# A change to a kernel

A Trainium2 kernel in raw Bass. Each change is traced through the code before it is run; then its result is given, and at the end why.

## The inputs

From the reference program:

~~~python
D_MODEL = 1024
BATCH = 1
SEQ = 4096
DEPTH = 2
N_A_LAYERS = DEPTH // 2
N_B_LAYERS = DEPTH - N_A_LAYERS
POOL_WINDOWS = (2, 4, 8, 16)
N_POOL_GROUPS = len(POOL_WINDOWS)
POOL_GROUP = D_MODEL // N_POOL_GROUPS
MAX_POOL = max(POOL_WINDOWS)
HEAD_DIM = 64
N_Q_HEADS = D_MODEL // HEAD_DIM
N_KV_HEADS = 4
Q_PER_KV = N_Q_HEADS // N_KV_HEADS
WINDOW = 128
BLOCK = 128
ROPE_THETA = 10000.0
N_GROUPS = 4
EXPERTS_PER_GROUP = 8
N_EXPERTS = N_GROUPS * EXPERTS_PER_GROUP
TOP_K_IN_GROUP = 2
D_EXPERT = 512
PLE_DIM = 256
EPS = 1e-6
kernel_name = 'yoco_pool_swa_sink_hier_moe_ple'
_drawn_inputs = setup_inputs
def setup_inputs(seed: int = 0) -> dict:
    key = jax.random.key(seed)
    ks = jax.random.split(key, 32)
    f32 = jnp.float32
    def nrm(k, shape, scale):
        return jax.random.normal(k, shape, f32) * scale
    D = D_MODEL
    QD = N_Q_HEADS * HEAD_DIM
    KD = N_KV_HEADS * HEAD_DIM
    positions = (jnp.arange(SEQ, dtype=jnp.int32)[None, :]
                 + jax.random.randint(ks[2], (BATCH, 1), 0, 1024, dtype=jnp.int32))
    return {
        'x': nrm(ks[0], (BATCH, SEQ, D), 1.0),
        'p': nrm(ks[1], (DEPTH, BATCH, SEQ, PLE_DIM), 1.0),
        'positions': positions,
        'g_mix': 1.0 + nrm(ks[3], (DEPTH, D), 0.05),
        'g_ffn': 1.0 + nrm(ks[4], (DEPTH, D), 0.05),
        'pool_w': nrm(ks[5], (N_A_LAYERS, N_POOL_GROUPS, POOL_GROUP, POOL_GROUP), POOL_GROUP ** -0.5),
        'pool_scale': 1.0 + nrm(ks[6], (N_A_LAYERS, D), 0.1),
        'g_kv': 1.0 + nrm(ks[7], (D,), 0.05),
        'w_k': nrm(ks[8], (D, KD), D ** -0.5),
        'w_v': nrm(ks[9], (D, KD), D ** -0.5),
        'w_q': nrm(ks[10], (N_B_LAYERS, D, QD), D ** -0.5),
        'w_o': nrm(ks[11], (N_B_LAYERS, QD, D), QD ** -0.5),
        'sinks': nrm(ks[12], (N_B_LAYERS, N_Q_HEADS), 0.5),
        'w_group_router': nrm(ks[13], (DEPTH, D, N_GROUPS), D ** -0.5),
        'b_group_router': nrm(ks[14], (DEPTH, N_GROUPS), 0.01),
        'w_expert_router': nrm(ks[15], (DEPTH, D, N_EXPERTS), D ** -0.5),
        'b_expert_router': nrm(ks[16], (DEPTH, N_EXPERTS), 0.01),
        'w_exp_gate': nrm(ks[17], (DEPTH, N_EXPERTS, D, D_EXPERT), D ** -0.5),
        'w_exp_up': nrm(ks[18], (DEPTH, N_EXPERTS, D, D_EXPERT), D ** -0.5),
        'w_exp_down': nrm(ks[19], (DEPTH, N_EXPERTS, D_EXPERT, D), D_EXPERT ** -0.5),
        'g_ple': 1.0 + nrm(ks[20], (DEPTH, D), 0.05),
        'w_ple_gate': nrm(ks[21], (DEPTH, D, D), D ** -0.5),
        'w_ple_up': nrm(ks[22], (DEPTH, PLE_DIM, D), 0.5 * PLE_DIM ** -0.5),
        'g_final': 1.0 + nrm(ks[23], (D,), 0.05),
    }
def setup_inputs(seed=0):
    import zlib
    import numpy as np
    out = dict(_drawn_inputs(seed))
    spreads = {}
    factors = {'g_kv': 4.008,
     'sinks': 24.594,
     'b_group_router': 3.15,
     'b_expert_router': 2.951,
     'g_ple': 5.188}
    for name, (base, spread) in spreads.items():
        noise = np.random.default_rng([zlib.crc32(name.encode()), seed]).standard_normal(out[name].shape)
        drawn = base * np.exp(spread * noise) if base else spread * noise
        out[name] = __import__('jax').numpy.asarray(drawn.astype(out[name].dtype))
    for name, factor in factors.items():
        out[name] = (out[name] * factor).astype(out[name].dtype)
    return out
~~~

## The kernel

This version passes the check below. Parts that the changes do not touch are left out, as marked.

~~~python
from contextlib import ExitStack
import numpy as np
import concourse.bass as bass
from concourse import mybir
F32 = mybir.dt.float32
BF16 = mybir.dt.bfloat16
I32 = mybir.dt.int32
U32 = mybir.dt.uint32
ALU = mybir.AluOpType
ACT = mybir.ActivationFunctionType
AX_X = mybir.AxisListType.X
P = 128
D = 1024
T = 4096
NT = T // P
KD = D // P
WINDOWS = (2, 4, 8, 16)
POOL_GROUP = D // len(WINDOWS)
TAIL = max(WINDOWS)
HEAD = 64
# ... lines 21 to 23 left out
NGRP = 4
EPG = 8
NE = NGRP * EPG
NLOG = NGRP + NE
# ... lines 28 to 33 left out
MAX_TILES = 2 * NT + NE
# ... lines 35 to 48 left out
def wait(eng, sem, value):
    if isinstance(value, int) and value <= 0:
        return
    eng.wait_ge(sem, value)
def done(t, u, ring=2):
    return 16 * ((t - u) // ring + 1) if isinstance(t, int) else t * (16 // ring) + (16 - 16 // ring * u)
class Mem:
# ... lines 56 to 58 left out
    def sb(self, name, shape, dt=F32):
        return self.stack.enter_context(self.nc.sbuf_tensor(f"{self.tag}_{name}", shape, dt))
    def ps(self, name, shape, dt=F32):
        return self.stack.enter_context(self.nc.psum_tensor(f"{self.tag}_ps_{name}", shape, dt))
    def sem(self, name):
        return self.nc.alloc_semaphore(f"{self.tag}_{name}")
    def sems(self, names):
        return [self.sem(n) for n in names.split()]
# ... lines 67 to 151 left out
def pool_phase(nc, A, C):
    RING = 4
    with ExitStack() as stack:
# ... lines 155 to 167 left out
        hn = m.sb("hn", [P, D])
        hnT = m.sb("hnT", [P, KD, P])
# ... lines 170 to 176 left out
        ps_log = m.ps("log", [P, 512])
# ... lines 178 to 182 left out
        ssh_done, msh_done, rsh_done, hn_done, hi_done, lo_done, T_done, hnT_done, log_done, logits_done = m.sems(
# ... lines 184 to 274 left out
        def _(dve):
# ... lines 276 to 282 left out
            def step(s, r):
                if isinstance(s, int) and s == 0:
                    weights()
                if has(s - 1):
                    u = (r - 1) % 2
                    dve.wait_ge(mix_done, s)
                    wait(dve, h1_stored[u], done(s - 3, u) if has(s - 3) else 0)
# ... lines 290 to 297 left out
                if has(s - 1):
# ... lines 299 to 301 left out
                    dve.scalar_tensor_tensor(out=hn[:], in0=h1[u][:], scalar=rsh[:, 0:1], in1=g_ffn[:],
                                             op0=ALU.mult, op1=ALU.mult).then_inc(hn_done, 1)
# ... lines 304 to 308 left out
                if has(s - 1):
                    dve.wait_ge(hi_done, s)
                    dve.wait_ge(hn_done, s)
                    dve.tensor_tensor(hrow[u][:, D:2 * D], hn[:], hrow[u][:, 0:D], ALU.subtract).then_inc(lo_done, 1)
# ... lines 313 to 318 left out
        def _(pe):
            def step(s, r):
                if has(s):
# ... lines 322 to 325 left out
                    for k in range(KD):
                        g = k * P // POOL_GROUP
                        c = slice(k * P, (k + 1) * P)
                        if first:
                            mm = mm3(pe, ps_pool[:, k, :], here[:, 0, c], here[:, 1, c], C.band_first[:, 0, g, :],
# ... lines 331 to 334 left out
                        for part in (0, 1):
                            mm = pe.matmul(ps_pool[:, k, 0:TAIL], before[:, part, c], C.band_prev[:, g, :],
                                           start=False, stop=part == 1)
                    mm.then_inc(pool_done, 1)
                if has(s - 2):
                    pe.wait_ge(hnT_done, s - 1)
                    wait(pe, logits_done, s - 2)
                    for k in range(KD):
                        mm = pe.matmul(ps_log[:, 0:NLOG], hnT[:, k, :], w_router[:, k, :], start=k == 0, stop=k == KD - 1)
                    mm.then_inc(log_done, 1)
                if has(s):
# ... lines 346 to 349 left out
                    for k in range(KD):
                        g, kk = divmod(k, POOL_GROUP // P)
                        mm = pe.matmul(ps_mix[:, g * POOL_GROUP:(g + 1) * POOL_GROUP], pooled[:, k, :], wpool[:, k, :],
                                       start=kk == 0, stop=kk == POOL_GROUP // P - 1)
                    mm.then_inc(mix_done, 1)
                if has(s - 1):
                    pe.wait_ge(hn_done, s)
                    wait(pe, hnT_done, s - 1)
                    for k in range(KD):
                        mm = pe.transpose(ps_T[:, k, :], hn[:, k * P:(k + 1) * P], C.ident[:])
                    mm.then_inc(T_done, 1)
            steps(pe, step)
def route_phase(nc, C, layer):
    with ExitStack() as stack:
# ... lines 364 to 378 left out
        both = m.sb("both", [P, NT, NE])
# ... lines 380 to 389 left out
        last = m.sb("last", [P, 1])
# ... lines 391 to 403 left out
        ps_before = m.ps("before", [P, NT, NE])
# ... lines 405 to 407 left out
        s, e_in, e_out, ranked, summed, hot_done, token_done, listed, chunk_mm = m.sems(
# ... lines 409 to 417 left out
        def _(pe):
            pe.wait_ge(ranked, 1)
            for h in (0, 1):
                tt = slice(h * NT // 2, (h + 1) * NT // 2)
                pe.matmul(ps_before[:, tt, :], C.before[:], both[:, tt, :], start=True, stop=True)
                mm = pe.matmul(ps_total[:, tt, :], C.ones[:], both[:, tt, :], start=True, stop=True)
            mm.then_inc(summed, 1)
            pe.wait_ge(listed, 1)
            for c in range(3):
                mm = pe.matmul(ps_chunk[0:1, c, :], per_chunk[:, c:c + 1], C.ident[:], start=True, stop=True)
            mm.then_inc(chunk_mm, 1)
            for b in range(2 * NT // B):
                pe.wait_ge(hot_done, b + 1)
                for j in range(B):
                    mm = pe.matmul(ps_token[:, 0:2 * MAX_TILES], is_lo[b % 2][:, j, :],
                                   token[b % 2][:, j, :, :].rearrange("p a b -> p (a b)"),
                                   start=b == 0 and j == 0, stop=b == 2 * NT // B - 1 and j == B - 1)
                mm.then_inc(token_done, 1)
# ... lines 436 to 568 left out
def experts_phase(nc, A, C, layer):
    with ExitStack() as stack:
# ... lines 571 to 585 left out
        hi_done, pool_lo, dve_lo, token_done, token_seen, gathered, gather_seen, xT_turned, all_stored = m.sems(
            "hi_done pool_lo dve_lo token_done token_seen gathered gather_seen xT_turned all_stored")
        gate_mm, up_mm, silu_done, a_mul, a_done, down_mm, y_done, y_stored = m.sems(
# ... lines 589 to 655 left out
        def _(act):
            act.sem_inc(down_mm, DOWN_OPEN)
            def hi_part(q, u, c):
                act.wait_ge(raw_loaded[c], 16 * q + 16)
                act.activation(w_hi[u][:, c * WCHUNK:(c + 1) * WCHUNK], raw[:, c, :], ACT.Copy).then_inc(hi_done, 1)
# ... lines 661 to 736 left out
        def _(pe):
            width = pe.shape_register(0)
            def into_f(ps, u, part, f):
                out = ps[:, 0:CW].shape_from_register(width)
                for j in range(KD):
# ... lines 742 to 746 left out
                    mm = pe.matmul(out, lo, x_hi, start=False, stop=j == KD - 1)
                return mm
            def chunk(q, u, follows, refill):
# ... lines 750 to 764 left out
                with pe.Fori(0, table(pe, 3, q, 1, CT)) as j:
                    at = bass.ds(j * P, P)
                    for n in (0, 1):
                        pe.wait_ge(y_done, 2 * (first + j) + n - 1 + Y_OPEN)
                        for f in range(KF):
                            pe.wait_ge(a_done, KF * q + f + 1 + A_OPEN)
                            w = slice(2 * KD * F + f * D + n * 512, 2 * KD * F + f * D + (n + 1) * 512)
                            mm = mm3(pe, ps_y[n][:], aT[:, 0, f, at], aT[:, 1, f, at], w_hi[u][:, w], w_lo[u][:, w],
                                     f == 0, f == KF - 1)
                        mm.then_inc(down_mm, 1)
            chunks(pe, chunk)
def split_weights(nc, C, tag, gains, jobs):
    depth = 4
    with ExitStack() as stack:
# ... lines 779 to 782 left out
        gain_loaded, gain_done, hi_done, lo_done = m.sems("gain_loaded gain_done hi_done lo_done")
        block = stack.enter_context(nc.Block())
        @block.sync
        def _(sp):
# ... lines 787 to 789 left out
            for n, (sources, _, hi, _) in enumerate(jobs):
                wait(sp, lo_done, n - depth + 1)
                for parts, rows in sources:
                    sp.dma_start(raw[n % depth][parts, 0:hi.shape[1]], rows).then_inc(raw_loaded[n % depth], 16)
# ... lines 794 to 816 left out
def rotary_tables(nc, A, C, cos, sin):
# ... lines 818 to 826 left out
    with ExitStack() as stack:
# ... lines 828 to 832 left out
        loaded, step_done, ready = m.sems("loaded step_done ready")
# ... lines 834 to 864 left out
def combine_phase(nc, A, C, layer, out):
    qkv = layer == 0
    with ExitStack() as stack:
# ... lines 868 to 872 left out
        rows = lambda w, k: [(slice(0, P), w[k * P:(k + 1) * P, :])]
        jobs = [(rows(A["w_ple_gate"][layer], k), g_ple[:, k:k + 1], wg[:, 0, k, :], wg[:, 1, k, :]) for k in range(KD)]
        jobs += [(rows(A["w_ple_up"][layer], k), None, wu[:, 0, k, :], wu[:, 1, k, :]) for k in range(KPLE)]
        if qkv:
# ... lines 877 to 880 left out
            cos = m.sb("cos", [P, NT, HEAD // 2])
            sin = m.sb("sin", [P, NT, HEAD // 2])
            gains += [(A["g_mix"][1], HEAD ** -0.5, g_q[:]), (A["g_kv"], 1.0, g_kv[:])]
            jobs += [(rows(A["w_q"][0], k), g_q[:, k:k + 1], wq[:, 0, k, :], wq[:, 1, k, :]) for k in range(KD)]
            for w, at in (("w_k", 0), ("w_v", KVW)):
                jobs += [(rows(A[w], k), g_kv[:, k:k + 1], wkv[:, 0, k, at:at + KVW], wkv[:, 1, k, at:at + KVW])
# ... lines 887 to 914 left out
        if not qkv:
            ps_x = m.ps("x", [P, 2, KD, P], BF16)
            ps_p = m.ps("p", [P, 2, KPLE, P], BF16)
        ps = [m.ps(f"b{i}", [P, 512]) for i in range(5)]
        ps_gate, ps_up = (ps[0], ps[2]), (ps[1], ps[3])
        ps_q, ps_kv = (ps[4], ps[0]), ps[1]
        g_loaded = m.sem("g_loaded")
        h_ld, p_ld, y_ld, h3_st, o_st = ([m.sem(f"{n}{u}") for u in (0, 1)] for n in ("h_ld", "p_ld", "y_ld", "h3_st", "o_st"))
        slot_done, slot_seen, part_done, h2_done, ss2_done, ms2_done, rs2_done = m.sems("slot_done slot_seen part_done h2_done ss2_done ms2_done rs2_done")
        xh_done, xl_done, ph_done, pl_done, x_mm, xT_done, pT_done = m.sems("xh_done xl_done ph_done pl_done x_mm xT_done pT_done")
        x_turned, p_turned, turn_open = m.sems("x_turned p_turned turn_open")
        gate_mm, up_mm, th_done, mid_done, h3_done = m.sems("gate_mm up_mm th_done mid_done h3_done")
        ss3_done, ms3_done, rs3_done, x3h_done, x3l_done, x3_turned = m.sems("ss3_done ms3_done rs3_done x3h_done x3l_done x3_turned")
        q_mm, kv_mm, v_done, rot_mul, rot_add, o_done, q_st = m.sems("q_mm kv_mm v_done rot_mul rot_add o_done q_st")
# ... lines 929 to 947 left out
        def _(sp):
# ... lines 949 to 953 left out
            def step(s, u, load, head, mid_, tail):
# ... lines 955 to 985 left out
                if tail and qkv:
# ... lines 987 to 989 left out
                    sp.wait_ge(v_done, t + 1)
# ... lines 991 to 1004 left out
        def _(pool):
            def step(s, u, load, head, mid_, tail):
                if load:
                    t = s + 2
                    wait(pool, h2_done, t - 1)
                    at = slice(t, t + 1) if isinstance(t, int) else bass.ds(t, 1)
# ... lines 1011 to 1026 left out
        def _(act):
            def step(s, u, load, head, mid_, tail):
                v = 1 - u
                if head:
                    t = s + 1
                    act.wait_ge(p_ld[v], done(t, v))
                    wait(act, p_turned if qkv else x_mm, 16 * t if qkv else t)
                    act.activation(ph[:, 0, :], p_in[v][:], ACT.Copy).then_inc(ph_done, 1)
# ... lines 1035 to 1038 left out
                if head:
# ... lines 1040 to 1043 left out
                    act.activation(x[:, 0, :], h2[v][:], ACT.Copy, scale=rs2[:, 0:1]).then_inc(xh_done, 1)
                if mid_:
# ... lines 1046 to 1053 left out
                    if qkv:
                        act.wait_ge(rs3_done, s + 1)
                        wait(act, x3_turned, 16 * s)
                        act.activation(x3[:, 0, :], h3[u][:], ACT.Copy, scale=rs3[:, 0:1]).then_inc(x3h_done, 1)
            steps(act, step)
        @block.vector
        def _(dve):
            if not qkv:
                dve.wait_ge(g_loaded, 16)
            def rotate(t, at, src, dst, heads, n, mm, mm_count, pairs):
                nf = HEAD // 2
# ... lines 1065 to 1067 left out
                w = heads * HEAD
                dve.wait_ge(mm, mm_count)
# ... lines 1070 to 1078 left out
                for half, op in ((0, ALU.subtract), (1, ALU.add)):
# ... lines 1080 to 1085 left out
                    last = dve.tensor_tensor(o, i0, i1, op)
                last.then_inc(rot_add, 1)
            def step(s, u, load, head, mid_, tail):
                v = 1 - u
                if head:
                    t = s + 1
                    at = slice(t, t + 1) if isinstance(t, int) else bass.ds(t, 1)
                    dve.wait_ge(h_ld[v], done(t, v))
                    dve.wait_ge(y_ld[v], 2 * done(t, v))
# ... lines 1095 to 1103 left out
                if tail and not qkv:
                    t = s - 1
                    dve.wait_ge(rs3_done, t + 1)
                    wait(dve, o_st[v], done(t - 2, v) if not isinstance(t, int) or t >= 2 else 0)
# ... lines 1108 to 1118 left out
                def residual(h):
                    c = slice(512 * h, 512 * h + 512)
# ... lines 1121 to 1130 left out
                if mid_:
                    if qkv:
                        wait(dve, h3_st[u], done(s - 2, u) if not isinstance(s, int) or s >= 2 else 0)
# ... lines 1134 to 1144 left out
                if tail and qkv:
                    t = s - 1
                    at = slice(t, t + 1) if isinstance(t, int) else bass.ds(t, 1)
                    wait(dve, q_st, 32 * t)
                    for h in (0, 1):
                        rotate(t, at, ps_q[h][:], q_out[:, 512 * h:512 * h + 512], 8, h, q_mm, 2 * t + h + 1, True)
                    rotate(t, at, ps_kv[:, 0:KVW], kv_out[:, 0:KVW], NKV, 2, kv_mm, t + 1, False)
                    dve.tensor_copy(kv_out[:, KVW:2 * KVW], ps_kv[:, KVW:2 * KVW]).then_inc(v_done, 1)
            steps(dve, step)
        @block.tensor
        def _(pe):
            def product(dst, lhs, w, kk, c):
                for k in range(kk):
                    mm = mm3(pe, dst, lhs[:, 0, k, :], lhs[:, 1, k, :], w[:, 0, k, c], w[:, 1, k, c], k == 0, k == kk - 1)
                return mm
            def step(s, u, load, head, mid_, tail):
                v = 1 - u
                def gate(h):
                    c = slice(512 * h, 512 * h + 512)
# ... lines 1164 to 1167 left out
                def up(h):
                    c = slice(512 * h, 512 * h + 512)
                    if qkv and h == 0:
                        wait(pe, rot_mul, 3 * (s - 2) + 3)
                        wait(pe, v_done, s - 1)
                    wait(pe, mid_done, 2 * s + h - 1)
                    product(ps_up[h][:], pT[u], wu, KPLE, c).then_inc(up_mm, 1)
                def turn_head():
# ... lines 1176 to 1183 left out
                    for h in (0, 1):
                        for k in range(KD):
                            mm = pe.transpose(ps_x[:, h, k, :], x[:, h, k * P:(k + 1) * P], C.ident_bf[:])
                    mm.then_inc(x_mm, 1)
# ... lines 1188 to 1205 left out
                if tail and qkv:
# ... lines 1207 to 1209 left out
                    product(ps_q[0][:], x3T, wq, KD, slice(0, 512)).then_inc(q_mm, 1)
                    if mid_:
                        pe.wait_ge(th_done, 2 * s + 1)
                    product(ps_q[1][:], x3T, wq, KD, slice(512, 1024)).then_inc(q_mm, 1)
                    if mid_:
                        pe.wait_ge(mid_done, 2 * s + 1)
                    product(ps_kv[:], x3T, wkv, KD, slice(0, 512)).then_inc(kv_mm, 1)
            steps(pe, step)
def attention_phase(nc, A, C):
    NP = NQ // 2
    HALF = NP // 2
    with ExitStack() as stack:
        m = Mem(nc, "att", stack)
        wo = m.sb("wo", [P, 2, KD, D], BF16)
        src = A["w_o"][0].rearrange("(jj s i e) n -> jj i s e n", jj=2, s=2, i=4)
        jobs = [([(slice(0, HEAD), src[c // 4, c % 4, 0]), (slice(HEAD, P), src[c // 4, c % 4, 1])], None,
# ... lines 1226 to 1228 left out
        w_router = m.sb("w_router", [P, KD, NLOG])
        bias = m.sb("bias", [P, NLOG])
        sink = m.sb("sink", [P, NQ])
        q_in = [m.sb(f"q_in{u}", [P, D]) for u in (0, 1)]
# ... lines 1233 to 1239 stand in the diff
        ER = 4
        ex = [m.sb(f"ex{i}", [P, 2, W + 1]) for i in range(ER)]
        pr = [m.sb(f"pr{i}", [P, 2, 2, W], BF16) for i in range(ER)]
        prT = [m.sb(f"prT{jj}", [P, 8, HALF, P], BF16) for jj in (0, 1)]
        mx, nmx, esum, rden = (m.sb(n, [P, NQ]) for n in ("mx", "nmx", "esum", "rden"))
        oT = m.sb("oT", [P, 2, KD, P], BF16)
        h4 = [m.sb(f"h4_{u}", [P, D]) for u in (0, 1)]
        hn = m.sb("hn", [P, D])
        hnT = m.sb("hnT", [P, KD, P])
# ... lines 1249 to 1262 stand in the diff
        pv_mm, oh_done, ol_done, wo_mm, h4_done = m.sems("pv_mm oh_done ol_done wo_mm h4_done")
        ss_done, ms_done, rs_done, hn_done, hi_done, lo_done, hnT_mm, hnT_done, log_mm, log_done = m.sems(
            "ss_done ms_done rs_done hn_done hi_done lo_done hnT_mm hnT_done log_mm log_done")
        q_t = C.q_rows.rearrange("(t p) d -> t p d", p=P)
# ... lines 1267 to 1287 left out
        def _(sp):
            with nc.allow_non_contiguous_dma(reason="sinks in head-pair order, once"):
                for jj in (0, 1):
                    for k in (0, 1):
                        sp.dma_start(sink[:, 8 * jj + k:8 * jj + 8:2],
                                     row(A["sinks"][0][8 * jj + 4 * k:8 * jj + 4 * k + 4])).then_inc(loaded, 16)
            sp.dma_start(q_in[0][:], q_t[0]).then_inc(q_ld[0], 16)
            sp.dma_start(kv_in[0][:], kv_t[0]).then_inc(kv_ld[0], 16)
            sp.dma_start(g_ffn[:], row(A["g_ffn"][1])).then_inc(loaded, 16)
            load_router(nc, sp, A, w_router, bias, 1, loaded)
            def turn(t, c):
                jj, i = divmod(c, HALF)
                sp.wait_ge(pl_done, pairs(t, c))
                sp.sem_inc(turn_open, 1)
                if i == 0 and not (isinstance(t, int) and t == 0):
                    sp.wait_ge(pv_mm, 2 * (t - 1) + jj + 1)
                    sp.sem_inc(turn_open, 1)
                sp.dma_start(prT[jj][:, :, i, :], pr[c % ER][:].rearrange("p a k n -> p (a k n)"),
                             transpose=True).then_inc(pT_turned[c % ER], 16)
# ... lines 1307 to 1313 stand in the diff
                    sp.dma_start(h3[u][:], h3_t[s]).then_inc(h3_ld[u], 16)
                for c in range(NP):
                    if cur:
                        turn(s, c)
                    if c == 5 and prev2:
                        sp.wait_ge(lo_done, s - 1)
                        sp.dma_start(row_t[s - 2], hrow[u][:]).then_inc(row_st[u], 16)
                    if c == 5 and load:
                        wait(sp, v_done, s + 1)
                        sp.dma_start(kv_in[u][:], kv_t[s + 2]).then_inc(kv_ld[u], 16)
# ... lines 1324 to 1331 left out
        def _(pool):
            for u in (0, 1):
                pool.memset(kT[u][:], 0.0).then_inc(fixed, 1)
                pool.memset(vp[u][:], 0.0).then_inc(fixed, 1)
            def heads(t, c):
                pool.wait_ge(rden_done, pairs(t, c))
                wait(pool, pT_turned[c % ER], turns(t, c - ER))
                pool.tensor_tensor(pr[c % ER][:, 0, :, :], ex[c % ER][:, :, 0:W],
                                   rden[:, 2 * c:2 * c + 2].unsqueeze(2).to_broadcast([P, 2, W]), ALU.mult).then_inc(ph_done, 1)
            def step(s, u, load, nxt, cur, prev, prev2):
                for c in range(NP):
                    if c < NP - 1 and cur:
                        heads(s, c + 1)
                    if c == NP - 1 and nxt:
                        heads(s + 1, 0)
                    if c == 0 and prev2:
                        pool.wait_ge(ms_done, s - 1)
                        wait(pool, hn_done, s - 2)
# ... lines 1350 to 1352 left out
        def _(act):
            def exps(t, c):
                act.wait_ge(nmx_done, pairs(t, c))
                wait(act, pl_done, pairs(t, c - ER))
                for k in (0, 1):
                    n = 2 * c + k
                    e = act.activation(ex[c % ER][:, k, :], score[c][:, k, :], ACT.Exp, bias=nmx[:, n:n + 1],
                                       accum_out=esum[:, n:n + 1])
                e.then_inc(e_done, 1)
# ... lines 1362 to 1368 stand in the diff
                for c in range(NP):
                    if c < NP - 3 and cur:
# ... lines 1371 to 1380 stand in the diff
                        act.activation(hrow[u][:, 0:D], hn[:], ACT.Copy).then_inc(hi_done, 1)
                    if c == 2 and prev:
                        out_hi(s - 1, 1)
                    if c == 2 and cur:
                        act.wait_ge(kv_ld[u], done(s, u))
                        wait(act, pv_mm, 2 * s)
# ... lines 1387 to 1396 stand in the diff
                        act.wait_ge(h4_done, 2 * s)
                        wait(act, ms_done, s - 1)
                        act.activation(junk[:], h4[v][:], ACT.Square, accum_out=ss[:]).then_inc(ss_done, 1)
            steps(act, step)
        @block.vector
        def _(dve):
            dve.wait_ge(loaded, 16 * 9)
            for c in range(NP):
                dve.tensor_copy(score[c][:, :, W:W + 1], sink[:, 2 * c:2 * c + 2].unsqueeze(2)).then_inc(top_open, 1)
            def top(t, c):
                dve.wait_ge(s_mm, pairs(t, c))
                wait(dve, e_done, pairs(t - 1, c))
                dve.sem_inc(top_open, 1)
# ... lines 1410 to 1416 stand in the diff
                dve.wait_ge(mx_done, pairs(t, c))
                dve.tensor_scalar(nmx[:, 2 * c:2 * c + 2], mx[:, 2 * c:2 * c + 2], -1.0, None, ALU.mult).then_inc(nmx_done, 1)
            def over(t, c):
                dve.wait_ge(e_done, pairs(t, c))
                dve.reciprocal(rden[:, 2 * c:2 * c + 2], esum[:, 2 * c:2 * c + 2]).then_inc(rden_done, 1)
            def rests(t, c):
                dve.wait_ge(ph_done, pairs(t, c))
                for k in (0, 1):
                    n = 2 * c + k
                    last = dve.scalar_tensor_tensor(out=pr[c % ER][:, 1, k, :], in0=ex[c % ER][:, k, 0:W], scalar=rden[:, n:n + 1],
                                                    in1=pr[c % ER][:, 0, k, :], op0=ALU.mult, op1=ALU.subtract)
                last.then_inc(pl_done, 1)
# ... lines 1429 to 1435 stand in the diff
                dve.wait_ge(wo_mm, 2 * t + n + 1)
                dve.wait_ge(h3_ld[par], done(t, par))
                if n == 0:
                    wait(dve, h4_st[par], done(t - 2, par) if not isinstance(t, int) or t >= 2 else 0)
                dve.tensor_tensor(h4[par][:, c], ps_x[:, c], h3[par][:, c], ALU.add).then_inc(h4_done, 1)
            def step(s, u, load, nxt, cur, prev, prev2):
                v = 1 - u
                for c in range(NP):
# ... lines 1444 to 1447 left out
                    if c == NP - 1 and nxt:
                        over(s + 1, 0)
                    if c == 0 and prev2:
                        dve.wait_ge(ss_done, s - 1)
# ... lines 1452 to 1470 stand in the diff
                        dve.tensor_tensor(vp[u][:, 1, :, :], vin, vp[u][:, 0, :, :], ALU.subtract).then_inc(v_done, 1)
                    if c == 3 and prev2:
                        dve.wait_ge(hi_done, s - 1)
                        dve.wait_ge(hn_done, s - 1)
                        dve.tensor_tensor(hrow[u][:, D:2 * D], hn[:], hrow[u][:, 0:D], ALU.subtract).then_inc(lo_done, 1)
# ... lines 1476 to 1479 left out
                    if c >= NP - 3 and nxt:
# ... lines 1481 to 1483 left out
                    if c == 7 and prev2:
                        dve.wait_ge(log_mm, s - 1)
                        at = slice(s - 2, s - 1) if isinstance(s, int) else bass.ds(s - 2, 1)
                        dve.tensor_tensor(C.logits[:, at, :].rearrange("p a b -> p (a b)"), ps_log, bias[:],
                                          ALU.add).then_inc(log_done, 1)
            steps(dve, step)
        @block.tensor
        def _(pe):
# ... lines 1492 to 1515 stand in the diff
            def project(n, jj):
                c = slice(512 * n, 512 * n + 512)
                for k in range(HALF * jj, HALF * jj + HALF):
                    mm = mm3(pe, ps_x[:, c], oT[:, 0, k, :], oT[:, 1, k, :], wo[:, 0, k, c], wo[:, 1, k, c],
                             k == 0, k == KD - 1)
                return mm
            def step(s, u, load, nxt, cur, prev, prev2):
                v = 1 - u
                for c in range(NP):
# ... lines 1525 to 1528 left out
                    if c >= NP - 3 and nxt:
                        scores(s + 1, v, c + 3 - NP)
                    if c == 0 and prev:
                        pe.wait_ge(ol_done, 2 * s - 1)
                        wait(pe, h4_done, 2 * (s - 1))
# ... lines 1534 to 1570 stand in the diff
            steps(pe, step)
class Shared:
    def __init__(self, nc, stack):
        m = Mem(nc, "all", stack)
        self.ident = m.sb("ident", [P, P])
        self.ident_bf = m.sb("ident_bf", [P, P], BF16)
        self.before = m.sb("before", [P, P])
# ... lines 1578 to 1585 left out
        self.mask = m.sb("mask", [P, 2 * P])
        self.mask_first = m.sb("mask_first", [P, 2 * P])
        self.logits = m.sb("logits", [P, NT, NLOG])
# ... lines 1589 to 1602 left out
        C = Shared(nc, stack)
# ... lines 1604 to 1625 left out
~~~

## The check

Each version is built for the chip and then run in the instruction-level simulator with its race detector on. The run must end, and the outputs must be finite and agree with the reference within bounds. A version can fail by a data race, a semaphore race, a deadlock, NaN or inf, wrong values, a read of memory that it has not written, or a refusal by the build. The simulator fills memory that was never written with NaN and refuses most reads of bytes that still belong to an earlier tile. The race detector takes semaphore waits and drains, with what follows from them, as order. Queue order serves between TensorE's matmuls and transposes, except in the row-tile case below; on another engine it does not order a compute instruction's write after an earlier compute instruction's read, whatever the distance. It also counts as data races, when nothing orders them, two engines on one PSUM bank and 32-partition quadrant, reads included; two matmuls from different row tiles of one tiling mode into one bank and quadrant; and two Pool instructions in which different Q7 cores both read or both write the same 16 partitions, the cores being counted from each operand's start partition. A wait on an engine's compute instruction covers its earlier compute instructions. Most reads of SBUF or PSUM bytes last written under another tensor's name are refused, padding included.

## Change 1, to the kernel above

~~~diff
--- before.py
+++ after.py
@@ -1233,7 +1233,8 @@
         kv_in = [m.sb(f"kv_in{u}", [P, 2 * KVW]) for u in (0, 1)]
         h3 = [m.sb(f"h3_{u}", [P, D]) for u in (0, 1)]
         qT = [m.sb(f"qT{u}", [P, NP, P]) for u in (0, 1)]
-        kT = [m.sb(f"kT{u}", [P, 2, 2, P]) for u in (0, 1)]
+        kT = [m.sb(f"kT{u}", [P, 2, P]) for u in (0, 1)]
+        k_turned = m.sb("k_turned", [P, 2, P])
         vp = [m.sb(f"v{u}", [P, 2, NKV, HEAD], BF16) for u in (0, 1)]
         W = 2 * P
         score = [m.sb(f"score{c}", [P, 2, W + 1]) for c in range(NP)]
@@ -1249,14 +1250,15 @@
         hrow = [m.sb(f"hrow{u}", [P, 2 * D], BF16) for u in (0, 1)]
         junk = m.sb("junk", [P, D])
         ss, ms, rs = (m.sb(n, [P, 1]) for n in ("ss", "ms", "rs"))
-        ps_s = m.ps("s", [P, 2, 2, W])
-        ps_o = m.ps("o", [P, 2, 512])
+        ps_s = [[m.ps(f"s{i}{k}", [P, 512]) for k in (0, 1)] for i in (0, 1)]
+        ps_o = m.ps("o", [P, 512])
         ps_x = m.ps("x", [P, D])
-        ps_t = m.ps("t", [P, D])
-        ps_log, ps_k = ps_t[:, 0:NLOG], ps_o[:, 0, 0:2 * P].rearrange("p (j n) -> p j n", j=2)
+        ps_t = m.ps("t", [P, HALF, P])
+        ps_log, ps_k = ps_t[:, 0, 0:NLOG], ps_t[:, 0:2, :]
         loaded, fixed = m.sems("loaded fixed")
         q_ld, kv_ld, h3_ld, h4_st, row_st = ([m.sem(f"{n}{u}") for u in (0, 1)] for n in ("q_ld", "kv_ld", "h3_ld", "h4_st", "row_st"))
-        turn_mm, qT_done, kT_done, vh_done, v_done = m.sems("turn_mm qT_done kT_done vh_done v_done")
+        k_mm, k_taken, q_mm, qT_done, kT_done, vh_done, v_done = m.sems(
+            "k_mm k_taken q_mm qT_done kT_done vh_done v_done")
         s_mm, top_open, mx_done, nmx_done, e_done, rden_done, ph_done, pl_done, turn_open = m.sems(
             "s_mm top_open mx_done nmx_done e_done rden_done ph_done pl_done turn_open")
         pT_turned = [m.sem(f"pT_turned{i}") for i in range(ER)]
@@ -1307,7 +1309,7 @@
             def step(s, u, load, nxt, cur, prev, prev2):
                 v = 1 - u
                 if load:
-                    wait(sp, turn_mm, s + 1)
+                    wait(sp, q_mm, 2 * s + 2)
                     sp.dma_start(q_in[u][:], q_t[s + 2]).then_inc(q_ld[u], 16)
                 if cur:
                     wait(sp, h4_done, 2 * (s - 1))
@@ -1362,7 +1364,7 @@
             def out_hi(t, jj):
                 act.wait_ge(pv_mm, 2 * t + jj + 1)
                 wait(act, wo_mm, 2 * t)
-                act.activation(oT[:, 0, HALF * jj:HALF * jj + HALF, :], ps_o[:, jj, :].rearrange("p (i n) -> p i n", i=HALF),
+                act.activation(oT[:, 0, HALF * jj:HALF * jj + HALF, :], ps_o[:].rearrange("p (i n) -> p i n", i=HALF),
                                ACT.Copy).then_inc(oh_done, 1)
             def step(s, u, load, nxt, cur, prev, prev2):
                 v = 1 - u
@@ -1371,10 +1373,14 @@
                         exps(s, c + 3)
                     if c >= NP - 3 and nxt:
                         exps(s + 1, c + 3 - NP)
-                    if c == 1 and nxt:
-                        act.wait_ge(turn_mm, s + 2)
+                    if c == 0 and nxt:
+                        act.wait_ge(k_mm, s + 2)
+                        wait(act, kT_done, s + 1)
+                        act.activation(k_turned[:], ps_k, ACT.Copy).then_inc(k_taken, 1)
+                    if c in (1, 2) and nxt:
+                        act.wait_ge(q_mm, 2 * (s + 1) + c)
                         wait(act, s_mm, NP * s)
-                        act.activation(qT[v][:], ps_t[:], ACT.Copy).then_inc(qT_done, 1)
+                        act.activation(qT[v][:, HALF * (c - 1):HALF * c, :], ps_t[:], ACT.Copy).then_inc(qT_done, 1)
                     if c == 1 and prev2:
                         act.wait_ge(hn_done, s - 1)
                         wait(act, row_st[u], done(s - 4, u) if not isinstance(s, int) or s >= 4 else 0)
@@ -1387,10 +1393,11 @@
                         act.wait_ge(fixed, 4)
                         vin = kv_in[u][:, KVW:2 * KVW].rearrange("p (j e) -> p j e", e=HEAD)
                         act.activation(vp[u][:, 0, :, :], vin, ACT.Copy).then_inc(vh_done, 1)
-                    if c == 3 and prev2:
-                        act.wait_ge(hnT_mm, s - 1)
+                    if c in (3, 5) and prev2:
+                        h = c // 4
+                        act.wait_ge(hnT_mm, 2 * (s - 2) + h + 1)
                         wait(act, log_mm, s - 2)
-                        act.activation(hnT[:], ps_t[:], ACT.Copy).then_inc(hnT_done, 1)
+                        act.activation(hnT[:, HALF * h:HALF * h + HALF, :], ps_t[:], ACT.Copy).then_inc(hnT_done, 1)
                     if c == 6 and cur:
                         out_hi(s, 0)
                     if c == 6 and prev:
@@ -1410,7 +1417,7 @@
                 mask = C.mask_first if isinstance(t, int) and t == 0 else C.mask
                 for k in (0, 1):
                     n = 2 * c + k
-                    last = dve.tensor_tensor_reduce(out=score[c][:, k, 0:W], in0=ps_s[:, c % 2, k, :], in1=mask[:],
+                    last = dve.tensor_tensor_reduce(out=score[c][:, k, 0:W], in0=ps_s[c % 2][k][:, 0:W], in1=mask[:],
                                                     scale=1.0, scalar=sink[:, n:n + 1], op0=ALU.add, op1=ALU.max,
                                                     accum_out=mx[:, n:n + 1])
                 last.then_inc(mx_done, 1)
@@ -1429,7 +1436,7 @@
             def out_lo(t, jj):
                 dve.wait_ge(oh_done, 2 * t + jj + 1)
                 h = slice(HALF * jj, HALF * jj + HALF)
-                dve.tensor_tensor(oT[:, 1, h, :], ps_o[:, jj, :].rearrange("p (i n) -> p i n", i=HALF), oT[:, 0, h, :],
+                dve.tensor_tensor(oT[:, 1, h, :], ps_o[:].rearrange("p (i n) -> p i n", i=HALF), oT[:, 0, h, :],
                                   ALU.subtract).then_inc(ol_done, 1)
             def residual(t, par, n):
                 c = slice(512 * n, 512 * n + 512)
@@ -1452,19 +1459,16 @@
                         dve.tensor_scalar(ms[:], ss[:], 1.0 / D, EPS, ALU.mult, ALU.add).then_inc(ms_done, 1)
                     if c == 1 and prev2:
                         dve.wait_ge(rs_done, s - 1)
-                        wait(dve, hnT_mm, s - 2)
+                        wait(dve, hnT_mm, 2 * (s - 2))
                         dve.scalar_tensor_tensor(out=hn[:], in0=h4[u][:], scalar=rs[:, 0:1], in1=g_ffn[:],
                                                  op0=ALU.mult, op1=ALU.mult).then_inc(hn_done, 1)
                     if c == 3 and prev:
                         out_lo(s - 1, 1)
                     if c == 4 and nxt:
-                        dve.wait_ge(turn_mm, s + 2)
+                        dve.wait_ge(k_taken, s + 2)
                         wait(dve, s_mm, NP * (s + 1))
                         dve.wait_ge(fixed, 4)
-                        for k in (0, 1):
-                            rows = slice(HEAD * k, HEAD * k + HEAD)
-                            last = dve.tensor_copy(kT[v][rows, :, k, :], ps_k[rows, :, :])
-                        last.then_inc(kT_done, 1)
+                        dve.tensor_copy(kT[v][:], k_turned[:]).then_inc(kT_done, 1)
                     if c == 4 and cur:
                         dve.wait_ge(vh_done, s + 1)
                         vin = kv_in[u][:, KVW:2 * KVW].rearrange("p (j e) -> p j e", e=HEAD)
@@ -1492,24 +1496,26 @@
             pe.wait_ge(loaded, 16 * 9)
             def scores(t, par, c):
                 if c < 3:
-                    pe.wait_ge(qT_done, t + 1)
+                    pe.wait_ge(qT_done, 2 * t + 2)
                     pe.wait_ge(kT_done, t + 1)
                 wait(pe, mx_done, pairs(t, c - 2))
                 jj = c // HALF
                 for b, keys in ((0, kT[1 - par]), (1, kT[par])):
-                    mm = pe.matmul(ps_s[:, c % 2, :, b * P:(b + 1) * P], qT[par][:, c, :], keys[:, jj, :, :],
-                                   start=True, stop=True)
+                    for k in (0, 1):
+                        rows = slice(HEAD * k, HEAD * k + HEAD)
+                        mm = pe.matmul(ps_s[c % 2][k][:, b * P:(b + 1) * P], qT[par][rows, c, :], keys[rows, jj, :],
+                                       start=True, stop=True)
                 mm.then_inc(s_mm, 1)
             def weigh(t, par, jj):
                 for i in range(HALF):
                     pe.wait_ge(pT_turned[i], turns(t, HALF * jj + i))
                 pe.wait_ge(v_done, t + 1)
-                wait(pe, ol_done, 2 * (t - 1) + jj + 1)
+                wait(pe, ol_done, 2 * t + jj)
                 products = [(b, val, v_part, p_part) for b, val in ((0, vp[1 - par]), (1, vp[par]))
                             for v_part, p_part in ((0, 0), (0, 1), (1, 0))]
                 for n, (b, val, v_part, p_part) in enumerate(products):
                     for k in (0, 1):
-                        out = ps_o[HEAD * k:HEAD * k + HEAD, jj, :].rearrange("p (i n) -> p i n", i=HALF)
+                        out = ps_o[HEAD * k:HEAD * k + HEAD, :].rearrange("p (i n) -> p i n", i=HALF)
                         mm = pe.matmul(out, val[:, v_part, 2 * jj + k, :], prT[jj][:, 4 * p_part + 2 * k + b, :, :],
                                        start=n == 0, stop=n == len(products) - 1)
                 mm.then_inc(pv_mm, 1)
@@ -1534,37 +1540,44 @@
                         project(0, 0)
                     if c == 1 and prev:
                         project(1, 0)
-                    if c == 1 and nxt:
-                        t = s + 1
-                        pe.wait_ge(q_ld[v], done(t, v))
-                        pe.wait_ge(kv_ld[v], done(t, v))
+                    if c == 0 and nxt:
+                        pe.wait_ge(kv_ld[v], done(s + 1, v))
                         wait(pe, log_done, s - 2)
-                        wait(pe, ol_done, 2 * s - 1)
-                        for k in range(KD):
-                            pe.transpose(ps_t[:, k * P:(k + 1) * P], q_in[v][:, k * P:(k + 1) * P], C.ident[:])
                         for j in (0, 1):
                             mm = pe.transpose(ps_k[:, j, :], kv_in[v][:, j * P:(j + 1) * P], C.ident[:])
-                        mm.then_inc(turn_mm, 1)
+                        mm.then_inc(k_mm, 1)
+                    if c in (1, 2) and nxt:
+                        if c == 1:
+                            pe.wait_ge(q_ld[v], done(s + 1, v))
+                            pe.wait_ge(k_taken, s + 2)
+                        else:
+                            pe.wait_ge(qT_done, 2 * (s + 1) + 1)
+                        for i in range(HALF):
+                            k = HALF * (c - 1) + i
+                            mm = pe.transpose(ps_t[:, i, :], q_in[v][:, k * P:(k + 1) * P], C.ident[:])
+                        mm.then_inc(q_mm, 1)
                     if c == 2 and prev:
                         weigh(s - 1, v, 1)
-                    if c == 3 and prev2:
-                        pe.wait_ge(hn_done, s - 1)
-                        if nxt:
-                            pe.wait_ge(qT_done, s + 2)
+                    if c in (3, 5) and prev2:
+                        if c == 5:
+                            pe.wait_ge(hnT_done, 2 * (s - 2) + 1)
+                        elif nxt:
+                            pe.wait_ge(hn_done, s - 1)
+                            pe.wait_ge(qT_done, 2 * (s + 2))
                         else:
+                            pe.wait_ge(hn_done, s - 1)
                             wait(pe, log_done, s - 2)
-                        for k in range(KD):
-                            mm = pe.transpose(ps_t[:, k * P:(k + 1) * P], hn[:, k * P:(k + 1) * P], C.ident[:])
+                        for i in range(HALF):
+                            k = HALF * (c // 4) + i
+                            mm = pe.transpose(ps_t[:, i, :], hn[:, k * P:(k + 1) * P], C.ident[:])
                         mm.then_inc(hnT_mm, 1)
                     if c == 4 and prev:
                         pe.wait_ge(ol_done, 2 * s)
                         project(0, 1).then_inc(wo_mm, 1)
                     if c == 6 and cur:
-                        if nxt:
-                            pe.wait_ge(kT_done, s + 2)
                         weigh(s, u, 0)
                     if c == 7 and prev2:
-                        pe.wait_ge(hnT_done, s - 1)
+                        pe.wait_ge(hnT_done, 2 * (s - 1))
                         for k in range(KD):
                             mm = pe.matmul(ps_log, hnT[:, k, :], w_router[:, k, :], start=k == 0, stop=k == KD - 1)
                         mm.then_inc(log_mm, 1)
~~~

### Trace

1. Hunks in order.
- SBUF: `kT[u]` shrinks to `[P, 2, P]`; new `k_turned` `[P, 2, P]`.
- PSUM: `ps_s` becomes four `[P, 512]` tensors; `ps_o` `[P, 512]`; `ps_t` `[P, HALF, P]`; `ps_k` moves from `ps_o` to `ps_t[:, 0:2, :]`.
- Semaphores: `turn_mm` replaced by `k_mm`, `k_taken`, `q_mm`.
- SP: `q_in` reload waits `q_mm >= 2s+2`.
- ACT: `out_hi` reads all of `ps_o`; new `k_turned` copy at c=0; `qT` copied in halves at c=1,2; `hnT` in halves at c=3,5.
- DVE: scores read from `ps_s[c % 2][k]`; `out_lo` reads all of `ps_o`; `hn` waits `hnT_mm >= 2(s-2)`; `kT` filled by one copy from `k_turned`.
- PE: `scores` uses 64-row operands; `weigh` waits `ol_done >= 2t+jj`; transposes split over c=0,1,2,3,5; `ol_done` and `kT_done` waits dropped; router waits `hnT_done >= 2(s-1)`.

2. Space. `qT` `[P, NP, P]` took a `[P, D]` copy, so NP=8, HALF=4. Banks: `ps_s` 4, `ps_o` 1, `ps_x` 2, `ps_t` 4·128·4 = 2048 bytes = 1. Total 8, as before (2+2+2+2). SBUF: `kT` loses 2×1024 bytes, `k_turned` adds 1024, a net shrink.

3. Row tiles. Operands start at partition 0 (k=0) or 64 (k=1). The Trainium skill, "PSUM — Partial Sum Buffer", says different row tiles must not share a bank at once. k=0 writes `ps_s[i][0]` and k=1 writes `ps_s[i][1]`, separate banks; both b write the same row tile per bank. `start=True` at b=1 clears bits, not data, and nothing accumulates. Both operands share the start partition. DVE reads columns 0:256, written by b=0,1. Reuse is held by `wait(pe, mx_done, pairs(t, c - 2))`, which covers both k reads.

4. Values. The old `kT[rows, :, k, :]` held zeros outside rows k, so a K=128 product equalled the product over rows 64k..64k+63 of `qT` with `ps_k[rows, jj, :]`. The new `keys[rows, jj, :]` is that slice. At t=0, `kT[1]` holds the memset zeros, ordered through DVE's `fixed >= 4` and `kT_done`. The `qT` halves: q column block `4(c-1)+i` lands at index `4(c-1)+i`. `c // 4` gives 0 at c=3 and 1 at c=5 on both PE and ACT.

5. `ps_t`, one bank, step s (tile s+1 turned, tile s-2 normalised). Counts: `k_mm` and `k_taken` reach s+2 in step s; `q_mm`, `qT_done` reach 2s+3 then 2s+4; `hnT_mm`, `hnT_done` reach 2s-3 then 2s-2.
- c=0: PE writes `ps_k`; ACT reads after `k_mm >= s+2`.
- c=1: PE waits `k_taken >= s+2`; ACT waits `q_mm >= 2(s+1)+1`. At s=-1: 1, 1.
- c=2: PE waits `qT_done >= 2s+3`; ACT waits `q_mm >= 2s+4`. At s=5: 13, 14.
- c=3: PE waits `qT_done >= 2(s+2)` = 14 at s=5; ACT waits `hnT_mm >= 2·3+1` = 7.
- c=5: PE waits `hnT_done >= 7`; ACT waits `hnT_mm >= 8`.
- c=7: PE waits `hnT_done >= 8`; DVE reads `ps_log` after `log_mm >= 4`.
- Next c=0 (s=6): `log_done >= 4`, the DVE read of step 5.

6. Early and late trips of `ps_t`. For s=0,1,2 the `log_done` wait at c=0 is skipped. Does the key transpose of step 0 overrun ACT's second `qT` copy of step -1? `scores(s + 1, v, 0..2)` runs on PE at c=5..7 of step -1 and waits `qT_done >= 2t+2` = 2, which orders it. Steps 1 and 2 close alike with 4 and 6. At s=31,32,33 (`nxt` false) c=3 waits `log_done >= s-2`, the previous step's DVE read. Every handover has a wait.

7. `k_turned`. First written by ACT at step -1, c=0; DVE reads it after `k_taken >= 1`. The rewrite in step s waits `kT_done >= s+1`, the copy of step s-1. The write to `kT[v]` keeps `s_mm >= NP*(s+1)`, after the scores of tile s that read it. A full-range SBUF fp32 copy between disjoint tensors is legal on DVE.

8. `ps_o`, now one bank. Uses run in order 2t+jj. `weigh` waits `ol_done >= 2t+jj`: weigh(0,0) skips, weigh(0,1) needs 1, weigh(31,1) needs 63. `out_lo` waits `oh_done`, so ACT's read precedes DVE's and both precede the next write. The k=0,1 groups use partitions 0-63 and 64-127, different quadrants, with K=128. The dropped `ol_done >= 2s-1` and `kT_done >= s+2` protected only `ps_k` inside `ps_o`.

9. `kv_in` reload. SP writes `kv_in[u]` (tile s+2) after `v_done >= s+1`. PE read tile s's keys at step s-1, c=0. Chain: `k_mm`, ACT copy, `k_taken`, DVE wait at step s-1 c=4, then DVE's `v_done` op at step s c=4. The DVE wait precedes that op, so the order follows. `q_in[u]`: `q_mm >= 2s+2` is both halves of tile s (s=0: 2).

10. `qT[v]` overwrite: `s_mm >= NP*s` covers tile s-1, the earlier reader. `hnT` overwrite: `log_mm >= s-2`. `hn` overwrite at c=1 waits `hnT_mm >= 2(s-2)`, both transposes of step s-1 (value 2s-4). The router reads after both halves.

11. Can the added waits form a cycle? PE issues `scores(s, 3+c)` early in slots c=0..4 (lines 1525-1528, left out), needing `mx_done`. DVE's placement of `top`, `over`, `rests`, `residual` is left out, so only printed orders are tested.
- ACT c=0: `exps(s,3)`, then `k_mm`. PE's key transposes follow `project(0, 0)`, which needs `ol_done >= 2s-1` and `h4_done >= 2(s-1)`. The old ACT c=1 wait on `turn_mm` stood behind the same; the earlier position holds back only the `k_turned` copy and `exps(s,4)`, both later than what those waits need from step s-1.
- PE c=1 needs `k_taken`, thus `exps(s,3)`, thus `top(s,3)` and scores(s,3), issued at PE c=0.
- PE c=2 needs ACT c=1, behind `exps(s,4)`, whose scores are PE c=1. `weigh(s-1, v, 1)` needs `ol_done >= 2s-1`, already met at c=0.
- ACT c=2: second `qT` copy needs PE c=2; `out_hi` follows it and `weigh` follows the transposes, same order on both.
- PE c=5 needs ACT c=3, which needs PE c=3. ACT c=5 `exps(s+1,0)` needs PE's c=5 scores, which need DVE c=4 `kT_done`, which needs `s_mm >= 8(s+1)` from PE c=4.
- weigh(s,0) at c=6 needs `ol_done >= 2s`, met at PE c=4.
Each wait points to the same or an earlier slot.

12. Semaphore counts. Each new semaphore has one incrementing engine in fixed order, and three names replace one.

13. Weighing. No race, cycle or value change appears in the printed lines. The riskiest new access is PE's c=0 write to `ps_k` in the shared `ps_t` bank, closed by `wait(pe, log_done, s - 2)` and, for s ≤ 2, by `pe.wait_ge(qT_done, 2 * t + 2)`. Next is the row-tile split, closed by one bank per k. Residual risk lies in the unprinted DVE slot order. The version is expected to pass.

Verdict before the run: it passes the check (chance of passing: 77 in 100).

### Result

The version passed the check. It also gave the right result on a Trainium2 chip.

## Why change 1 passed

A near version failed with a data race:

~~~text
PsumBankConflict: PSUM bank conflict (core 0): DVE READ(att_ps_s) and the earlier PE WRITE(att_ps_s) both use PSUM bank 0, partitions 0-31, and nothing orders them: the earlier instruction is PE instruction #14160 and engine DVE is only synchronized with PE instructions through #14157.
Prior Instruction I-9365 :  PE Matmult out=[dt.float32@att_ps_s_set+384:[[1024, 128], [1, 128]]] in=[dt.float32@att_kT0_set:[[256, 64], [1, 128]], dt.float32@att_qT0_set+128:[[1024, 64], [1, 128]]] start_tensor_calc=True stop_tensor_calc=True tile_size=(64, 128) tile_position=(0, 0) 
[cut]
~~~

From that version to this one (the hunks that bear on the fault; 12 others are left out):

~~~diff
--- before.py
+++ after.py
@@ -1250,12 +1251,13 @@
         junk = m.sb("junk", [P, D])
         ss, ms, rs = (m.sb(n, [P, 1]) for n in ("ss", "ms", "rs"))
-        ps_s = m.ps("s", [P, 2, 2, W])
-        ps_o = m.ps("o", [P, 2, 512])
+        ps_s = [[m.ps(f"s{i}{k}", [P, 512]) for k in (0, 1)] for i in (0, 1)]
+        ps_o = m.ps("o", [P, 512])
         ps_x = m.ps("x", [P, D])
-        ps_t = m.ps("t", [P, D])
-        ps_log, ps_k = ps_t[:, 0:NLOG], ps_o[:, 0, 0:2 * P].rearrange("p (j n) -> p j n", j=2)
+        ps_t = m.ps("t", [P, HALF, P])
+        ps_log, ps_k = ps_t[:, 0, 0:NLOG], ps_t[:, 0:2, :]
         loaded, fixed = m.sems("loaded fixed")
         q_ld, kv_ld, h3_ld, h4_st, row_st = ([m.sem(f"{n}{u}") for u in (0, 1)] for n in ("q_ld", "kv_ld", "h3_ld", "h4_st", "row_st"))
-        turn_mm, qT_done, kT_done, vh_done, v_done = m.sems("turn_mm qT_done kT_done vh_done v_done")
+        k_mm, k_taken, q_mm, qT_done, kT_done, vh_done, v_done = m.sems(
+            "k_mm k_taken q_mm qT_done kT_done vh_done v_done")
         s_mm, top_open, mx_done, nmx_done, e_done, rden_done, ph_done, pl_done, turn_open = m.sems(
             "s_mm top_open mx_done nmx_done e_done rden_done ph_done pl_done turn_open")
@@ -1411,5 +1418,5 @@
                 for k in (0, 1):
                     n = 2 * c + k
-                    last = dve.tensor_tensor_reduce(out=score[c][:, k, 0:W], in0=ps_s[:, k, c % 2, :], in1=mask[:],
+                    last = dve.tensor_tensor_reduce(out=score[c][:, k, 0:W], in0=ps_s[c % 2][k][:, 0:W], in1=mask[:],
                                                     scale=1.0, scalar=sink[:, n:n + 1], op0=ALU.add, op1=ALU.max,
                                                     accum_out=mx[:, n:n + 1])
@@ -1490,5 +1497,5 @@
             def scores(t, par, c):
                 if c < 3:
-                    pe.wait_ge(qT_done, t + 1)
+                    pe.wait_ge(qT_done, 2 * t + 2)
                     pe.wait_ge(kT_done, t + 1)
                 wait(pe, mx_done, pairs(t, c - 2))
~~~

The near version broke at the score banks. The rule comes from the Trainium skill, "PSUM — Partial Sum Buffer": two engines must not use one bank and 32-partition quadrant at once, even at different columns. The message applies it.

In the near version `ps_s` was `[P, 2, 2, W]`, indexed `ps_s[:, k, c % 2, ...]`. Each k held 512 fp32, one bank, so the row tiles were apart, but both parities of `c` shared each bank. The named write, I-9365 at `att_ps_s_set+384`, is 256 + 128: k=0, odd `c`, b=1, bank 0. `wait(pe, mx_done, pairs(t, c - 2))` lets TensorE write pair c before DVE has read pair c-1. The only printed DVE read of `ps_s` is the `tensor_tensor_reduce` in `top`. It has waited on `s_mm` for its own pair, through #14157, so the unordered write #14160 belongs to the next pair.

The original kernel has the same wait; there `ps_s[:, c % 2, ...]` gave each parity its own bank.

This version needs both splits, and `ps_s = [[m.ps(f"s{i}{k}", [P, 512]) for k in (0, 1)] for i in (0, 1)]` gives them: four banks, so the `c - 2` wait names the last reader of the bank being written. Shrinking `ps_o` and `ps_t` to one bank each keeps the total at 4+1+2+1 = 8.

The trace in hindsight. Step 3 decided it, with steps 5 to 8 closing the shared `ps_t` and `ps_o` banks. Step 3 showed one bank per k and reuse under `mx_done`, but did not say that the split by `c % 2` is what makes a `c - 2` wait enough; step 13 ranked `ps_k` above the score banks, where the near version broke. Steps 3 and 6 rest on the left-out `pairs` and `steps`; step 11 rests on the left-out placement of `scores(s, ...)`, `top`, `over`, `rests` and `residual`. The pass settles that doubt: the run ended without a cycle.

To carry over. When a double-buffered PSUM output is re-indexed to separate row tiles, work out the bank of each index and check that both the row tile and the buffer parity select different banks, since the reuse wait covers only the reader two trips back.
